# A change to a kernel

A Trainium2 kernel in Tile. Each change is traced through the code before it is run; then its result is given, and at the end why.

## The inputs

From the reference program:

~~~python
D_MODEL = 1024
BATCH = 1
SEQ = 1024
DEPTH = 1
HEAD_DIM = 64
N_Q_HEADS = 8
N_KV_HEADS = 2
Q_PER_KV = N_Q_HEADS // N_KV_HEADS
ATTN_WIDTH = N_Q_HEADS * HEAD_DIM
KV_WIDTH = N_KV_HEADS * HEAD_DIM
ROPE_PAIRS = HEAD_DIM // 4
ROPE_THETA = 10000.0
Q_BLOCK = 128
POOL_WINDOWS = (2, 4, 8, 16)
N_POOL_GROUPS = len(POOL_WINDOWS)
POOL_WIDTH = D_MODEL - ATTN_WIDTH
POOL_GROUP_DIM = POOL_WIDTH // N_POOL_GROUPS
MIX_WIDTH = ATTN_WIDTH + POOL_WIDTH
IN_WIDTH = ATTN_WIDTH + 2 * KV_WIDTH + POOL_WIDTH
D_FF = ((8 * D_MODEL // 3 + 255) // 256) * 256
GRID_W = 64
EPS = 1e-6
kernel_name = "hybrid_gqa_axialrope_multiscale_pool_swiglu"
_drawn_inputs = setup_inputs
def setup_inputs(seed: int = 0) -> dict:
    key = jax.random.key(seed)
    ks = jax.random.split(key, 14)
    f32 = jnp.float32
    def nrm(k, shape, fan_in):
        return jax.random.normal(k, shape, f32) * fan_in ** -0.5
    def gain(k, shape):
        return 1.0 + 0.05 * jax.random.normal(k, shape, f32)
    res_scale = (2 * DEPTH) ** -0.5
    return {
        "x": jax.random.normal(ks[0], (BATCH, SEQ, D_MODEL), f32),
        "norm1_g": gain(ks[1], (DEPTH, D_MODEL)),
        "w_in": nrm(ks[2], (DEPTH, D_MODEL, IN_WIDTH), D_MODEL),
        "q_norm_g": gain(ks[3], (DEPTH, HEAD_DIM)),
        "k_norm_g": gain(ks[4], (DEPTH, HEAD_DIM)),
        "pool_w": nrm(ks[5], (DEPTH, N_POOL_GROUPS, POOL_GROUP_DIM, POOL_GROUP_DIM), POOL_GROUP_DIM),
        "pool_b": 0.02 * jax.random.normal(ks[6], (DEPTH, N_POOL_GROUPS, POOL_GROUP_DIM), f32),
        "pool_scale": gain(ks[7], (DEPTH, POOL_WIDTH)),
        "w_out": nrm(ks[8], (DEPTH, MIX_WIDTH, D_MODEL), MIX_WIDTH) * res_scale,
        "norm2_g": gain(ks[9], (DEPTH, D_MODEL)),
        "w_gate": nrm(ks[10], (DEPTH, D_MODEL, D_FF), D_MODEL),
        "w_up": nrm(ks[11], (DEPTH, D_MODEL, D_FF), D_MODEL),
        "w_down": nrm(ks[12], (DEPTH, D_FF, D_MODEL), D_FF) * res_scale,
    }
def setup_inputs(seed=0):
    import zlib
    import numpy as np
    out = dict(_drawn_inputs(seed))
    spreads = {}
    factors = {'q_norm_g': 8.0, 'k_norm_g': 8.0, 'pool_b': 5.816, 'pool_scale': 2.678, 'norm2_g': 3.146}
    for name, (base, spread) in spreads.items():
        noise = np.random.default_rng([zlib.crc32(name.encode()), seed]).standard_normal(out[name].shape)
        drawn = base * np.exp(spread * noise) if base else spread * noise
        out[name] = __import__('jax').numpy.asarray(drawn.astype(out[name].dtype))
    for name, factor in factors.items():
        out[name] = (out[name] * factor).astype(out[name].dtype)
    return out
~~~

## The kernel

This version passes the check below. Parts that the changes do not touch are left out, as marked.

~~~python
from contextlib import ExitStack
import numpy as np
import concourse.bass as bass
import concourse.tile as tile
from concourse import mybir
from concourse.masks import make_identity
from concourse._compat import with_exitstack
F32 = mybir.dt.float32
F32R = mybir.dt.float32r
BF16 = mybir.dt.bfloat16
I32 = mybir.dt.int32
AF = mybir.ActivationFunctionType
ALU = mybir.AluOpType
AX = mybir.AxisListType.X
P = 128
S = 1024
D = 1024
NT = S // P
NK = D // P
HD = 64
NQ = 8
NKV = 2
AW = NQ * HD
KW = NKV * HD
PW = 512
NG = 4
WINDOWS = (2, 4, 8, 16)
FF = 2816
NF = FF // P
HALF = S // 2
GRID_W = 64
THETA = 10000.0
EPS = 1e-6
PAD = 8
EDGE = NG * 2 * PAD
NCONST = EDGE + 2 * NK + 2 * NG
PARTS = NK // 2
AHEAD = 2
NSLOT = 33
NRAW = 3
K = {
# ... lines 42 to 47 left out
KORDER = (4, 5, 6, 7, 0, 1, 2, 3)
def rope_tables():
    pairs = HD // 4
    pos = np.arange(S)
    row = (pos // GRID_W).astype(np.float32)
    col = (pos % GRID_W).astype(np.float32)
    inv = np.float32(THETA) ** (-np.arange(pairs, dtype=np.float32) / np.float32(pairs))
    ar = row[:, None] * inv[None, :]
    ac = col[:, None] * inv[None, :]
    cr, sr, cc, sc = np.cos(ar), np.sin(ar), np.cos(ac), np.sin(ac)
    cos = np.concatenate([cr, cr, cc, cc], axis=1)
    sin = np.concatenate([-sr, sr, -sc, sc], axis=1)
    return np.stack([cos, sin]).astype(np.float32)
def edge_counts():
    e = np.ones((NG, 2, PAD), np.float32)
    for g, w in enumerate(WINDOWS):
        h = w // 2
        for t in range(h):
            e[g, 0, t] = 1.0 / (t + h)
        for i in range(h - 1):
            e[g, 1, i] = 1.0 / (w - 1 - i)
    return e.reshape(-1)
def columns(v):
    return np.asarray(v).reshape(-1, P).T
def halves_swapped(v):
    return np.asarray(v).reshape(2, 2, HD // 4)[:, ::-1].reshape(-1)
def head_gains(inputs):
    rows = []
    for name in ("q_norm_g", "k_norm_g"):
        g = inputs[name][0]
        rows += [np.asarray(g), halves_swapped(g)]
    return np.ascontiguousarray(np.broadcast_to(np.concatenate(rows), (P, 4 * HD)))
def pack_constants(inputs):
    rows = np.broadcast_to(edge_counts(), (P, EDGE))
    cols = [columns(inputs[n][0]) for n in ("norm1_g", "norm2_g", "pool_b", "pool_scale")]
    return np.ascontiguousarray(np.concatenate([rows] + cols, axis=1))
class Nothing:
    def __getattr__(self, name):
        return self
    def __call__(self, *args, **kwargs):
        return self
    def __getitem__(self, key):
        return self
    def __enter__(self):
        return self
    def __exit__(self, *args):
        return False
class Job:
    def __init__(self, gen, ready, rank):
        self.gen, self.ready, self.rank, self.spec, self.done = gen, ready, rank, None, False
        self.need, self.cost, self.waits = float("inf"), 0.0, []
    def advance(self):
        self.spec = next(self.gen, None)
        self.done = self.spec is None
        if isinstance(self.spec, list):
            self.waits += [(job, self.cost) for job in self.spec]
        elif not self.done:
            self.cost += self.spec[1]
class Flow:
    LATENCY = 0.15
    DMA_LATENCY = 2.2
    DMA_RATE = 280e3
    def __init__(self, ranks, engines="ADG"):
        self.ranks, self.all, self.work = ranks, [], 0.0
        self.now = 0.0
        self.free = dict.fromkeys(engines, 0.0)
        self.jobs = []
        self.wire = 0.0
        self.held = {}
    def start(self, job):
        while isinstance(job.spec, list):
            if not all(d.done for d in job.spec):
                return float("inf")
            job.ready = max([job.ready] + [d.ready for d in job.spec])
            job.advance()
        return float("inf") if job.done else max(self.free[job.spec[0]], job.ready)
    def issue(self, limit):
        best, first = None, (float("inf"),)
# ... lines 126 to 131 left out
        at = first[-1]
# ... lines 133 to 139 left out
    def pump(self):
        while self.issue(self.now):
            pass
    def add(self, gen, after=None):
        rank = self.ranks[len(self.all)] if self.ranks else 0.0
        job = Job(gen, self.now + self.LATENCY if after is None else after, rank)
        self.all.append(job)
        job.advance()
        self.jobs.append(job)
        return job
    def finish(self, jobs):
        for job in jobs:
            while not job.done:
                if not self.issue(float("inf")) and not job.done:
                    raise RuntimeError("a job waits for one that is never issued")
            self.now = max(self.now, job.ready)
    def tensor(self, cost, *jobs):
        self.pump()
        self.finish(jobs)
        for job in jobs:
            job.need = min(job.need, self.work)
        self.now += cost
        self.work += cost
    def claim(self, name, count):
        held = self.held.setdefault(name, [])
        if len(held) >= count:
            jobs = [j for j in held if j is not None]
            job = min(jobs, key=lambda j: (not j.done, j.ready))
            self.finish([job])
            for j in (job, jobs[0]):
                j.need = min(j.need, self.work)
            held.remove(job)
        held.append(None)
    def roomier(self, a, b, count):
        def free(name):
            held = self.held.setdefault(name, [])
            if len(held) < count:
                return False, 0.0
            return min(((not j.done, j.ready) for j in held if j is not None), default=(True, float("inf")))
        return min(a, b, key=free)
    def hold(self, name, job):
        held = self.held[name]
        held[held.index(None)] = job
    def needs(self):
        for job in reversed(self.all):
            for other, before in job.waits:
                other.need = min(other.need, job.need - (job.cost - before))
        return [job.need - job.cost for job in self.all]
    def load(self, size, after=0.0):
        self.wire = max(self.wire, after) + size / self.DMA_RATE
        return self.wire + self.DMA_LATENCY
    def quicker(self, *ways):
        return min(ways, key=lambda w: self.free[w[0]] + w[1])
def act(n, extra=0.0):
    return "A", 0.1 + 0.00084 * n + extra
def dve(n):
    return "D", 0.07 + 0.00104 * n
def dve_fast(n):
    return "D", 0.07 + 0.00056 * n
def pool(n):
    return "G", 0.1 + 0.00215 * n
def pool_scale(n):
    return "G", 0.1 + 0.00098 * n
# ... lines 203 to 207 left out
):
    nc = tc.nc
    def sb(stack, name, bufs=1, side=None):
        return stack.enter_context(tc.tile_pool(name=name, bufs=bufs, side=side, reuse_waits="tile"))
# ... lines 212 to 214 left out
    ps1 = ctx.enter_context(tc.tile_pool(name="ps1", bufs=4, space=bass.MemoryType.PSUM))
    pairs = ExitStack()
    ps2 = pairs.enter_context(tc.tile_pool(name="ps2", bufs=2, space=bass.MemoryType.PSUM))
    const = sb(ctx, "const")
    small = sb(ctx, "small", bufs=2)
    ident = const.tile([P, P], F32, name="ident")
    if not isinstance(nc, Nothing):
        make_identity(nc, ident)
    warm = const.tile([P, 1], F32, name="warm")
    nc.vector.memset(warm, 0.0)
    nc.scalar.activation(warm, warm, AF.Exp)
    pk = const.tile([P, NCONST], F32, name="pk")
# ... lines 227 to 230 left out
    PASSES = ((0, 0), (0, 1), (1, 0))
    flow = Flow(ranks)
    def bank(dt=F32):
        flow.claim("b1", 4)
        return ps1.tile([P, 512], dt, tag="b1", name="b1")
    def bank2(dt=F32):
        flow.claim("b2", 2)
        return ps2.tile([P, 1024], dt, tag="b2", name="b2")
    def split(hi, lo, src, n, both=False):
        way = flow.quicker(act(n), dve_fast(n), pool_scale(n)) if both else act(n)
        yield way
        if way[0] == "A":
            nc.scalar.activation(hi, src, AF.Copy)
        elif way[0] == "D":
            nc.vector.tensor_copy(hi, src)
        else:
            nc.gpsimd.tensor_scalar(hi, src, 1.0, 1.0, op0=ALU.mult, op1=ALU.mult)
        if both:
            yield from combine(n, lo, src, hi.bitcast(F32), ALU.subtract)
        else:
            yield dve(n)
            nc.vector.tensor_tensor(lo, src, hi.bitcast(F32), op=ALU.subtract)
    def combine(n, dst, a, b, op):
        way = flow.quicker(dve(n), pool(n))
        yield way
        (nc.gpsimd if way[0] == "G" else nc.vector).tensor_tensor(dst, a, b, op=op)
    def rstd(ssq, count, n, r):
        ms = small.tile([P, n], F32, tag=f"ms{n}", name="ms")
        i = small.tile([P, n], I32, tag=f"ri{n}", name="ri")
        a = small.tile([P, n], F32, tag=f"ra{n}", name="ra")
# ... lines 261 to 274 left out
    qp = qp_pool.tile([P, NT, D], F32, name="qp")
    wk = sb(ctx, "wk", bufs=NSLOT)
    rawp = sb(ctx, "raw", bufs=NRAW)
    keys, values = ExitStack(), ExitStack()
    held = sb(values, "vv", side="right")
    vv = held.tile([P, NT, NKV, 2, HD], F32R, name="vv")
    identr = held.tile([P, P], F32R, name="identr")
    nc.vector.tensor_copy(identr, ident)
    fold = held.tile([P, 2, P], F32R, name="fold")
# ... lines 284 to 286 left out
    kT = sb(keys, "kT").tile([P, NKV, 2, S], F32R, name="kT")
    def work(dt=F32, n=D):
        return wk.tile([P, n], dt, tag="wk", name="wk")
    readers = []
    def fetch(view, src, n=D):
        raw = rawp.tile([P, n], F32, tag="raw", name="raw")
        nc.sync.dma_start(view(raw), src)
        old = readers[-NRAW] if len(readers) >= NRAW else None
        readers.append(None)
        after = 0.0 if old is None else old.ready
        return raw, flow.load(P * n * 4, after), len(readers) - 1
    def consume(token, job):
        readers[token] = job
        return job
    hs = [[[work(F32R) for _ in range(NK // 2)] for _ in range(2)] for _ in range(2)]
    def hT(a, k, c0, n):
        h, c = divmod(c0, HALF)
        o = (k % 2) * HALF + c
        return hs[a][h][k // 2][:, o:o + n]
# ... lines 306 to 321 left out
    def load_x(ts, pieces=1):
        n = D // pieces
        for t in ts:
            for i in range(pieces):
                nc.sync.dma_start(qp[:, t, i * n:(i + 1) * n], x2d[t * P:(t + 1) * P, i * n:(i + 1) * n])
                at = flow.load(P * n * 4)
                for k in range(i * n // P, (i + 1) * n // P):
                    x_at[t, k] = at
    rx = const.tile([P, NT], F32, name="rx")
    ssq1 = const.tile([P, NT], F32, name="ssq1")
    rx_job, x_turned = {}, {}
    def stats_x(ts):
        def squares():
            for t in ts:
                yield act(D, 0.1)
                nc.scalar.activation(work(), qp[:, t, :], AF.Square, accum_out=ssq1[:, t:t + 1])
            c = slice(ts[0], ts[-1] + 1)
            yield from rstd(ssq1[:, c], D, len(ts), rx[:, c])
        job = flow.add(squares(), max(x_at[t, NK - 1] for t in ts))
        for t in ts:
            rx_job[t] = job
# ... lines 343 to 345 left out
        def evacuate(hi, lo, pt, k):
            yield act(n, 0.05)
            nc.scalar.activation(hi, pt[:, :n], AF.Copy, scale=g1[:, k:k + 1])
            yield dve(n)
            nc.vector.scalar_tensor_tensor(lo, pt[:, :n], g1[:, k:k + 1], hi.bitcast(F32), op0=ALU.mult, op1=ALU.subtract)
# ... lines 351 to 372 left out
        def evacuate():
            r = rx[:, t:t + 1]
            yield [rx_job[t]]
            yield act(KW, 0.1)
            nc.scalar.activation(qp[:, t, AW:AW + KW], pk[:, 0:KW], AF.Copy, scale=r)
            pv = pk[:, KW:2 * KW].rearrange("p (h d) -> p h d", d=HD)
            hi, lo = vv[:, t, :, 0, :], vv[:, t, :, 1, :]
            yield act(KW, 0.1)
            nc.scalar.activation(hi, pv, AF.Copy, scale=r)
            yield dve(KW)
            nc.vector.scalar_tensor_tensor(lo, pv, r, hi.bitcast(F32), op0=ALU.mult, op1=ALU.subtract)
# ... lines 384 to 386 left out
    tabs = {}
    def tables(raw, gb):
        src = raw.rearrange("p (j t d) -> p j t d", j=2, d=HD)
        for i, sc in ((1, 1.0), (0, HD ** -0.5)):
            r = work().rearrange("p (j t d) -> p j t d", j=2, d=HD)
            for j in range(2):
                yield dve(512)
                nc.vector.scalar_tensor_tensor(
                    r[:, j], src[:, j], sc, gb[:, i, j, :].unsqueeze(1).to_broadcast([P, NT, HD]),
                    op0=ALU.mult, op1=ALU.mult)
            tabs[i] = r
    def load_tables():
        gb = work(n=4 * HD).rearrange("p (i j d) -> p i j d", i=2, d=HD)
        nc.sync.dma_start(gb.rearrange("p i j d -> p (i j d)"), gains)
        raw, at, tok = fetch(lambda v: v.rearrange("p (j t d) -> p j t d", j=2, d=HD), rope.rearrange("j (t p) d -> p j t d", p=P))
        return consume(tok, flow.add(tables(raw, gb), at))
    def swap_mult(dst, src, table, heads):
        q5 = src.rearrange("p (h r s e) -> p h r s e", r=2, s=2, e=E4)
        t5 = dst.rearrange("p (h r s e) -> p h r s e", r=2, s=2, e=E4)
        B = table.rearrange("p (r s e) -> p r s e", r=2, s=2)
        for s in range(2):
            yield from combine(
                heads * HD // 2, t5[:, :, :, s, :], q5[:, :, :, 1 - s, :],
                B[:, :, s, :].unsqueeze(1).to_broadcast([P, heads, 2, E4]), ALU.mult)
    def k_finish(t0, n):
        yield [kv_job[t] for t in range(t0, t0 + n)]
        ts = slice(t0, t0 + n)
        part = lambda i: qp[:, ts, AW + i * KW:AW + (i + 1) * KW]
        raw, sq, qn, t1 = (part(i) for i in range(4))
        h4 = lambda v: v.rearrange("p t (h d) -> p t h d", d=HD)
        m = n * NKV
        ssq = small.tile([P, m], F32, tag="hs", name="hs")
        r = small.tile([P, m], F32, tag="hr", name="hr")
# ... lines 420 to 427 left out
        B = tabs[1][:, 1, ts, :].rearrange("p t (r s e) -> p t r s e", r=2, s=2)
# ... lines 429 to 449 left out
            def evacuate(t, pt):
                yield act(512)
                nc.scalar.activation(
                    kT.rearrange("p h c s -> p (h c) s")[:, :, t * P:(t + 1) * P],
                    pt.bitcast(F32).rearrange("p (j s) -> p j s", s=P), AF.Copy)
# ... lines 455 to 458 left out
    def hv(v):
        return v.rearrange("p (h d) -> p h d", d=HD)
    def q_tile(t):
# ... lines 462 to 469 left out
        raw = qp[:, t, 0:AW]
        if t % 2 == 0:
            q_sums[t // 2] = [small.tile([P, 2, NQ], F32, tag=g, name=g) for g in ("qs", "qr")]
        ssq, r = q_sums[t // 2]
        def scaled():
            yield act(AW, 0.05)
            nc.scalar.activation(raw, pq, AF.Copy, scale=rx[:, t:t + 1])
            yield act(AW)
            nc.scalar.activation(pq, raw, AF.Square)
            yield dve(AW)
            nc.vector.tensor_reduce(ssq[:, t % 2], hv(pq), axis=AX, op=ALU.add)
        first = flow.add(scaled())
# ... lines 482 to 485 left out
            def root():
                yield [job for _, job in both]
                flat = lambda v: v.rearrange("p t h -> p (t h)")
                yield from rstd(flat(ssq), HD, 2 * NQ, flat(r))
# ... lines 490 to 492 left out
        yield
    def q_rotate(t, r, first):
        dst = qp[:, t, 0:AW]
        yield [first]
        w = work()
        qn, tmp = w[:, 0:AW], w[:, AW:D]
        yield from combine(AW, hv(qn), hv(dst), r.unsqueeze(2).to_broadcast([P, NQ, HD]), ALU.mult)
        yield from combine(AW, hv(dst), hv(qn), tabs[0][:, 0, t, :].unsqueeze(1).to_broadcast([P, NQ, HD]), ALU.mult)
        yield from swap_mult(tmp, qn, tabs[0][:, 1, t, :], NQ)
        yield from combine(AW, dst, dst, tmp, ALU.add)
# ... lines 503 to 505 left out
    def diagonals():
        dgs, ones = work(), work(n=P)
        nc.gpsimd.memset(ones, 1.0)
        def diagonal(t):
            yield [rx_job[t]]
            yield dve(P)
            nc.vector.tensor_scalar(dgs[:, t * P:(t + 1) * P], ident, rx[:, t:t + 1], None, op0=ALU.mult)
        dg_jobs.extend(flow.add(diagonal(t)) for t in range(NT))
        return dgs, ones
    def spread_r(dgs, ones):
        rb.append(work())
        for h in range(2):
            pr = bank()
            flow.tensor(0.86, *dg_jobs[4 * h:4 * h + 4])
            nc.tensor.matmul(pr, ones, dgs[:, h * HALF:(h + 1) * HALF], start=True, stop=True)
            def evacuate(h, pr):
                yield act(HALF)
                nc.scalar.activation(rb[0][:, h * HALF:(h + 1) * HALF], pr, AF.Copy)
            rb_jobs.append(flow.add(evacuate(h, pr)))
            flow.hold("b1", rb_jobs[-1])
# ... lines 526 to 540 left out
            def evacuate(h, pu):
                yield [rb_jobs[h]]
                yield dve(HALF)
                nc.vector.tensor_tensor(u[:, PAD + h * HALF:PAD + (h + 1) * HALF], pu, rb[0][:, h * HALF:(h + 1) * HALF], op=ALU.mult)
# ... lines 545 to 549 left out
    def windows(g, u, jobs):
# ... lines 551 to 563 left out
        for s, (c0, cn) in enumerate(((0, hw), (S - hw + 1, hw - 1))):
            if cn == 0:
                continue
            ec = small.tile([P, PAD], F32, tag="ec", name="ec")
# ... lines 568 to 573 left out
        yield from split(ph, pl, pooled, S, both=True)
    def load_pw():
        raw, at, tok = fetch(lambda v: v.rearrange("p (g d) -> p g d", d=P), pool_w[0].rearrange("g c d -> c g d"), NG * P)
        pw = work(F32R)
        return pw.rearrange("p (c g d) -> p c g d", c=2, d=P), consume(tok, flow.add(split(pw[:, 0:NG * P], pw[:, NG * P:], raw, NG * P), at))
    def pool_mix(g):
        flow.tensor(0, pooled_parts[g])
        ph, pl = us.pop(g)
        for h in range(2):
# ... lines 583 to 585 left out
            for i, (a, b) in enumerate(PASSES):
                nc.tensor.matmul(py, pw[:, a, g, :], (ph, pl)[b][:, cs], start=(i == 0), stop=(i == 2))
            def evacuate(h, py):
                yield dve(HALF)
                nc.vector.tensor_scalar(
                    qp[:, 4 * h:4 * h + 4, AW + g * P:AW + (g + 1) * P], py.rearrange("p (t s) -> p t s", s=P),
                    pb[:, g:g + 1], psc[:, g:g + 1], op0=ALU.add, op1=ALU.mult)
# ... lines 593 to 595 left out
    ssq2 = const.tile([P, 2, NT], F32, name="ssq2")
    wo, qT, pn, mix, po, pts, osb, attn_job = [], {}, {}, {}, {}, {}, {}, {}
    def load_wo():
        if len(wo) == NK:
            return
        k = len(wo)
        raw, at, tok = fetch(lambda v: v, w_out2[k * P:(k + 1) * P, :])
        hi, lo = work(F32R), work(F32R)
        wo.append((hi, lo, consume(tok, flow.add(split(hi, lo, raw, D, both=True), at))))
    def prep_q(t):
        qs = work(F32R).rearrange("p (h b d) -> p h b d", h=NQ, b=2)
        def parts():
            yield [q_job[t]]
            yield from split(qs[:, :, 0, :], qs[:, :, 1, :], qp[:, t, 0:AW].rearrange("p (h d) -> p h d", d=HD), AW, both=True)
        ready = flow.add(parts())
        dst = work(F32R)
        qT[t] = [dst]
        return ready, qs, dst
    def turn_q(t):
        ready, qs, dst = prepared[t]
        pt = bank2(F32R)
        flow.tensor(0.43, ready)
        for j in range(8):
            nc.tensor.transpose(pt[:, j * P:(j + 1) * P], qs[:, j].rearrange("p c d -> p (c d)"), identr)
        def evacuate():
            yield act(1024)
            nc.scalar.activation(dst, pt.bitcast(F32), AF.Copy)
        job = flow.add(evacuate())
        qT[t].append(job)
        flow.hold("b2", job)
    def prep_mix(t):
        mix[t] = [work(F32R).rearrange("p (k s) -> p k s", s=P) for _ in range(2)]
        def parts():
            yield list(mix_ready)
            yield from split(mix[t][0][:, 4:8, :].rearrange("p g s -> p (g s)"), mix[t][1][:, 4:8, :].rearrange("p g s -> p (g s)"), qp[:, t, AW:D], PW, both=True)
        attn_job[t] = [flow.add(parts())]
    sbank = {}
    def score_part(t, kv, i):
# ... lines 634 to 643 left out
        sm = small.tile([P, 1], F32, tag="sm", name="sm", bufs=4)
        def weigh():
            nm = small.tile([P, 1], F32, tag="nm", name="nm", bufs=4)
            yield dve(S)
            nc.vector.tensor_reduce(nm, s, axis=AX, op=ALU.max, negate=True)
            yield act(S, 0.15)
            nc.scalar.activation(pe, s, AF.Exp, bias=nm, accum_out=sm)
        def normalise(first):
            yield [first]
            rs = small.tile([P, 1], F32, tag="rsm", name="rsm", bufs=4)
            yield dve(1)
            nc.vector.reciprocal(rs, sm)
            yield pool_scale(S)
            nc.gpsimd.tensor_scalar(pe, pe, rs, 1.0, op0=ALU.mult, op1=ALU.mult)
        first = flow.add(weigh())
        flow.hold("b2", first)
        pn[t, h] = pe, flow.add(normalise(first))
    def trans(t, kv, c):
        pt = bank()
        for j in range(4):
            pe, job = pn[t, 4 * kv + j]
            flow.tensor(0.107, job)
            nc.tensor.transpose(pt[:, j * P:(j + 1) * P], pe[:, c * P:(c + 1) * P], ident)
        ps = work(F32R).rearrange("p (b s) -> p b s", b=2)
        job = flow.add(split(ps[:, 0], ps[:, 1], pt, 512))
        flow.hold("b1", job)
        pts[t, kv, c] = ps, job
    def av(t, kv, c):
        if c == 0:
            po[t, kv] = bank()
        vt = vv[:, c, kv].rearrange("p c d -> p (c d)")
        ps, job = pts.pop((t, kv, c))
        flow.tensor(0.43, job)
        for b in range(2):
            nc.tensor.matmul(po[t, kv], vt, ps[:, b], start=(c == 0 and b == 0), stop=(c == NT - 1 and b == 1))
        if c == NT - 1:
            o = work(F32R).rearrange("p (b s) -> p b s", b=2)
            osb[t, kv] = o, flow.add(split(o[:, 0], o[:, 1], po[t, kv], 512))
    def folded(t, kv):
        o, job = osb.pop((t, kv))
        pf = po.pop((t, kv))
        flow.tensor(0.43, job)
        for i, (j, b) in enumerate(((0, 0), (0, 1), (1, 0), (1, 1))):
            nc.tensor.matmul(pf[:, 0:2 * P], fold[:, j], o[:, b].rearrange("p (i j s) -> p i j s", j=2, s=P)[:, :, j, :], start=(i == 0), stop=(i == 3))
        m = [mix[t][b][:, 2 * kv:2 * kv + 2, :].rearrange("p g s -> p (g s)") for b in range(2)]
        job = flow.add(split(m[0], m[1], pf[:, 0:2 * P], 256))
        flow.hold("b1", job)
        attn_job[t].append(job)
    x2_job = {}
    class OutProj:
        def __init__(self, t, c, rows=None):
            self.t, self.c, self.i = t, c, 0
            self.cs = slice(c * 512, (c + 1) * 512)
            self.rows = rows
        def run(self, n):
            for _ in range(min(n, NK - self.i)):
                k = KORDER[self.i]
                if self.i == 0:
                    self.py = bank()
                    if self.rows is None:
                        self.xr, at, self.tok = fetch(lambda v: v, x2d[self.t * P:(self.t + 1) * P, self.cs], 512)
                    else:
                        self.xr, self.tok = self.rows[0][:, self.cs], self.rows[2]
                j = attn_job[self.t]
                flow.tensor(0.648, wo[k][2], *(j[:1] if k >= 4 else j[1 + k // 2:2 + k // 2]))
                for i, (a, b) in enumerate(PASSES):
                    nc.tensor.matmul(self.py, mix[self.t][a][:, k, :], wo[k][b][:, self.cs], start=(self.i == 0 and i == 0), stop=(self.i == NK - 1 and i == 2))
                self.i += 1
                if self.i == NK:
                    job = flow.add(self.close())
                    flow.hold("b1", job)
                    x2_job[self.t, self.c] = consume(self.tok, flow.add(self.squares(job)))
        def close(self):
            t = self.t
            yield dve(512)
            nc.vector.tensor_tensor(qp[:, t, self.cs], self.py, self.xr, op=ALU.add)
        def squares(self, job):
            yield [job]
            yield act(512, 0.1)
            nc.scalar.activation(self.xr, qp[:, self.t, self.cs], AF.Square, accum_out=ssq2[:, self.c, self.t:self.t + 1])
    def run(gen):
        for _ in gen:
            pass
    def weave(tiles, ts=None):
        turns = turn_x(ts) if ts else None
        for i, b in enumerate([b for g in [kv_tile(t) for t in tiles] for b in [g] * NK]):
            next(b, None)
            if turns and i % len(tiles) == 0:
                next(turns, None)
    units = [(t, kv) for t in range(NT) for kv in range(NKV)]
    parts = 8 * len(units)
    made = [0]
    prepared = {}
    def score_to(p):
        while made[0] <= min(p, parts - 1):
            m = made[0]
            t, i = divmod(m, 16)
            if i == K["next_prep"] and t + 1 < NT:
                prepared[t + 1] = prep_q(t + 1)
            score_part(*units[m // 8], m % 8)
            made[0] += 1
            if i == K["next_turn"] and t + 1 < NT:
                turn_q(t + 1)
    h2, x2n, x2n_job = {}, {}, {}
    late = {}
    def open_ffn():
        late["ps"] = ctx.enter_context(tc.tile_pool(name="ps3", bufs=4, space=bass.MemoryType.PSUM))
        late["ring"] = sb(ctx, "ring", bufs=AHEAD + 1)
    def open_silu():
        late["half"] = sb(ctx, "half", bufs=7, side="right")
        late["sums"] = work()
    def any_bank():
        name = flow.roomier("b1", "b3", 4)
        flow.claim(name, 4)
        return (ps1 if name == "b1" else late["ps"]).tile([P, 512], F32, tag=name, name=name), name
    def after(jobs):
        yield jobs
    def pieces(dt=F32R):
        return work(dt).rearrange("p (b s) -> p b s", b=2)
    def split_after(t, src, *waits):
        yield list(waits)
        yield from split(t[:, 0], t[:, 1], src, 512, both=True)
    def norm_rows(t0, n):
        r = small.tile([P, n], F32, tag="hr", name="hr")
        def scales():
            yield [x2_job[t, c] for t in range(t0, t0 + n) for c in range(2)]
            sq = small.tile([P, n], F32, tag="hs", name="hs")
            yield dve(1)
            nc.vector.tensor_tensor(sq, ssq2[:, 0, t0:t0 + n], ssq2[:, 1, t0:t0 + n], op=ALU.add)
            yield from rstd(sq, D, n, r)
        def scaled(first, i):
            yield [first]
            way = flow.quicker(act(D, 0.1), dve_fast(D), pool_scale(D))
            yield way
            dst, src, sc = x2n[t0 + i], qp[:, t0 + i, :], r[:, i:i + 1]
            if way[0] == "A":
                nc.scalar.activation(dst, src, AF.Copy, scale=sc)
            elif way[0] == "D":
                nc.vector.tensor_scalar(dst, src, sc, None, op0=ALU.mult)
            else:
                nc.gpsimd.tensor_scalar(dst, src, sc, 1.0, op0=ALU.mult, op1=ALU.mult)
        first = flow.add(scales())
        for i in range(n):
            x2n[t0 + i] = work()
            x2n_job[t0 + i] = flow.add(scaled(first, i))
    def turn_h(h, k):
        pt, name = any_bank()
        for i in range(4):
            flow.tensor(0.107, x2n_job[4 * h + i])
            nc.tensor.transpose(pt[:, i * P:(i + 1) * P], x2n[4 * h + i][:, k * P:(k + 1) * P], ident)
        dst = pieces()
        def evacuate():
            yield act(512, 0.05)
            nc.scalar.activation(dst[:, 0], pt, AF.Copy, scale=g2[:, k:k + 1])
            yield dve(512)
            nc.vector.scalar_tensor_tensor(dst[:, 1], pt, g2[:, k:k + 1], dst[:, 0].bitcast(F32), op0=ALU.mult, op1=ALU.subtract)
        h2[h, k] = dst, flow.add(evacuate())
        return pt, name, h2[h, k][1]
    def spare():
        i = late.setdefault("n", 0)
        late["n"] += 1
        if i % 2 == 0:
            late["spare"] = pieces(F32)
        return late["spare"][:, i % 2]
    t_split = {}
    def sums_of(i, p12, n12, job12, p22, n22, job22):
        j = i + PARTS
        t1, t2, t3, t4 = (spare() for _ in range(4))
        a, b = h2[0, i][0], h2[0, j][0]
        f32 = lambda v: v.bitcast(F32)
        def scaled():
            yield act(512, 0.05)
            nc.scalar.activation(t3, p12, AF.Copy, scale=g2[:, i:i + 1])
        def fused(dst, pt, k, minus, *waits):
            yield list(waits)
            yield dve(512)
            nc.vector.scalar_tensor_tensor(dst, pt, g2[:, k:k + 1], minus, op0=ALU.mult, op1=ALU.subtract)
        def then(dst, x, y, op, *waits):
            yield list(waits)
            yield from combine(512, dst, x, y, op)
        j1 = flow.add(fused(t1, p12, i, f32(a[:, 0]), job12, h2[0, i][1]))
        j3 = flow.add(scaled())
        flow.hold(n12, flow.add(after([j1, j3])))
        j1 = flow.add(then(t1, t1, f32(a[:, 1]), ALU.subtract, j1))
        j2 = flow.add(fused(t2, p22, j, t1, job22, j1))
        j3 = flow.add(fused(t3, p22, j, t3, job22, j3))
        flow.hold(n22, flow.add(after([j2, j3])))
        j4 = flow.add(then(t4, f32(b[:, 0]), t2, ALU.subtract, j2, h2[0, j][1]))
        j4 = flow.add(then(t4, t4, f32(b[:, 1]), ALU.add, j4))
        earlier = [job for p in range(2 * (i // 2)) for job in t_split[p]] if i < 3 else t_split[2]
        t_split[i] = []
        for name, t, job in (("T1", t1, j1), ("T2", t2, j2), ("T3", t3, j3), ("T4", t4, j4)):
            if name == "T4" and i == PARTS - 1:
                last_sum.append((t, job, earlier))
                continue
            dst = pieces()
            h2[name, i] = dst, flow.add(split_after(dst, t, job, *earlier))
            t_split[i].append(h2[name, i][1])
    last_sum = []
    def split_last(after):
        t, job, earlier = last_sum[0]
        dst = pieces()
        h2["T4", PARTS - 1] = dst, flow.add(split_after(dst, t, job, after, *earlier))
    def moving(name, i):
        if name[0] == "T":
            return h2[name, i]
        return h2[int(name[2]) - 1, i + NK // 2 * (int(name[1]) - 1)]
    STEADY = ("A11", "S1", "A12", "S2", "S3", "S4", "A22")
    FIRST = ("A11", "A12", "A21", "A22", "A11")
    blocks = [(kind, i) for i in range(NF // 2) for kind in "gu"]
    stream = [(b, name) for b in range(len(blocks)) for name in (FIRST if b == 0 else STEADY)]
    raws, ready, done = {}, [], {}
    at_step, steps, hooks_down = [0], {}, {}
    def fetch_half(b, j):
        if b < len(blocks) and len(raws.setdefault(b, [])) == j:
            kind, p = blocks[b]
            raws[b].append(fetch(
                lambda v: v.rearrange("p (k n) -> p k n", n=2 * P),
                (w_gate2 if kind == "g" else w_up2)[j * HALF:(j + 1) * HALF, 2 * p * P:2 * (p + 1) * P].rearrange("(k p) n -> p k n", p=P)))
    def make_operand(b, name):
        for j in range(2):
            fetch_half(b, j)
        (r0, at0, tok0), (r1, at1, tok1) = raws[b]
        r = [v.rearrange("p (k n) -> p k n", n=2 * P) for v in (r0, r1)]
        tile_ = late["ring"].tile([P, 2, PARTS, P], F32R, tag="ring", name="ring")
        hi, lo = tile_[:, 0], tile_[:, 1]
        a11, a21 = r[0][:, 0:PARTS, 0:P], r[0][:, 0:PARTS, P:]
        a12, a22 = r[1][:, 0:PARTS, 0:P], r[1][:, 0:PARTS, P:]
        n = PARTS * P
        made = done.setdefault(b, {})
        def third():
            yield [made["A11"]]
            yield from combine(n, a11, a11, a21, ALU.subtract)
        if name == "S1":
            made["sub"] = flow.add(third(), max(at0, flow.now + flow.LATENCY))
        def parts():
            src = {"A11": a11, "A12": a12, "A22": a22, "S3": a11}.get(name, a21)
            if name == "S3":
                yield [made["sub"]]
            elif name == "S1":
                yield [made["sub"]]
                yield from combine(n, a21, a21, a22, ALU.add)
            elif name == "S2":
                yield [made["sub"], made["S1"]]
                yield from combine(n, a21, a22, a11, ALU.subtract)
            elif name == "S4":
                yield [made["S2"]]
                yield from combine(n, a21, a12, a21, ALU.subtract)
            yield from split(hi, lo, src, n, both=True)
        job = flow.add(parts(), max(at0, at0 if name in ("A11", "S3") else at1, flow.now + flow.LATENCY))
        made[name] = job
        if name not in ("A12", "A22"):
            consume(tok0, job)
        if name not in ("A11", "S3"):
            consume(tok1, job)
        return tile_, job
    def prepare(n):
        while len(ready) < min(n, len(stream)):
            ready.append(make_operand(*stream[len(ready)]))
    def operand(name):
        n = at_step[0]
        for h in steps.pop(name, ()):
            h()
        assert stream[n][1] == name
        prepare(n + AHEAD + 1)
        at_step[0] += 1
        return ready[n]
    def product(bank_, w, name, start=True, stop=True):
        for i in range(PARTS):
            x, job = moving(name, i)
            flow.tensor(0.64, w[1], job)
            for j, (a, b) in enumerate(PASSES):
                nc.tensor.matmul(bank_, w[0][:, a, i], x[:, b], start=(start and i == 0 and j == 0), stop=(stop and i == PARTS - 1 and j == 2))
    silu, gated, g_job, users = {}, {}, {}, []
    def emit(b, q, psum, name, plus, *waits):
        kind, p = blocks[b]
        f, h = 2 * p + int(q[0]) - 1, int(q[1]) - 1
        if kind == "g":
            s = late["half"].tile([P, HALF], F32, tag="half", name="silu")
            def first():
                yield list(waits)
                if plus is None:
                    yield act(512)
                    nc.scalar.activation(s, psum, AF.Silu)
                else:
                    yield dve(512)
                    nc.vector.tensor_tensor(s, psum, plus, op=ALU.add)
            def second(job):
                yield [job]
                if plus is not None:
                    yield act(512)
                    nc.scalar.activation(s, s, AF.Silu)
            job = flow.add(first())
            silu[q] = s, flow.add(second(job))
        else:
            if q == "11":
                hi, lo = (lambda t: (t[:, 0], t[:, 1]))(pieces())
            else:
                hi, lo = (late["half"].tile([P, HALF], F32R, tag="half", name="g") for _ in range(2))
            gated[f, h] = hi, lo
            s, sjob = silu[q]
            def first():
                yield list(waits)
                yield dve(512)
                nc.vector.tensor_tensor(psum, psum, plus, op=ALU.add)
                yield [sjob]
                yield dve(512)
                nc.vector.tensor_tensor(s, psum, s, op=ALU.mult)
            def second(job):
                yield [job]
                yield from split(hi, lo, s, 512, both=True)
            job = flow.add(first())
            g_job[f, h] = flow.add(second(job))
        flow.hold(name, job)
        return job
    def copied(dst, psum, *waits):
        def gen():
            yield list(waits)
            yield act(512)
            nc.scalar.activation(dst, psum, AF.Copy)
        return flow.add(gen())
    def added(dst, a, psum, *waits):
        def gen():
            yield list(waits)
            yield dve(512)
            nc.vector.tensor_tensor(dst, psum, a, op=ALU.add)
        return flow.add(gen())
    def block(b, hooks):
        steps.update(hooks)
        u, x = late["sums"][:, 0:HALF], late["sums"][:, HALF:]
        def bank_of(name, moving_name):
            py, held = any_bank()
            product(py, operand(name), moving_name)
            return py, held
        b1, n1 = bank_of("A11", "B11")
        j1 = copied(u, b1, *users)
        flow.hold(n1, j1)
        b5, n5 = bank_of("S1", "T1")
        b2, n2 = bank_of("A12", "B21")
        e11 = emit(b, "11", b2, n2, u, j1)
        b6, n6 = bank_of("S2", "T2")
        j2 = added(u, u, b6, e11)
        flow.hold(n6, j2)
        j3 = added(x, u, b5, j2, *users)
        flow.hold(n5, j3)
        b7, n7 = bank_of("S3", "T3")
        j4 = added(u, u, b7, j3)
        e22 = emit(b, "22", b7, n7, x, j4)
        b3, n3 = bank_of("S4", "B22")
        e12 = emit(b, "12", b3, n3, x, j3)
        b4, n4 = bank_of("A22", "T4")
        users[:] = [e22, e12, emit(b, "21", b4, n4, u, j4)]
    def plain_tile(f, h, *fills):
        py, name = any_bank()
        for i, (n, fill) in enumerate(fills):
            prepare(n + 1)
            product(py, ready[n], f"B{stream[n][1][2]}{h + 1}", start=i == 0, stop=i == 1)
            prepare(fill)
        return emit(0, f"{f + 1}{h + 1}", py, name, None)
    wd, wd_raw = {}, {}
    def fetch_wd(f):
        wd_raw[f] = fetch(lambda v: v, w_down2[f * P:(f + 1) * P, :])
    def split_wd(f, c):
        raw, at, tok = wd_raw[f]
        t = pieces()
        wd[f, c] = t, consume(tok, flow.add(split(t[:, 0], t[:, 1], raw[:, c * 512:(c + 1) * 512], 512, both=True), at))
    def down(p, last):
        rows = (4, 5, 6, 7, 0, 1, 2, 3)
        for c in range(2):
            cs = slice(c * 512, (c + 1) * 512)
            banks = {}
            parts = [(t, f) for f in ((1, 0) if c == 0 else (0, 1)) for t in rows[:2]] + [(t, f) for t in rows[2:6] for f in range(2)] + [(t, f) for f in range(2) for t in rows[6:]]
            for n, (t, f) in enumerate(parts):
                start, stop = t not in banks, t in banks
                if start:
                    banks[t] = any_bank()
                py, name = banks[t]
                w, job = wd[2 * p + f, c]
                h, o = divmod(t * P, HALF)
                flow.tensor(0.64, job, g_job[2 * p + f, h])
                for i, (a, b) in enumerate(PASSES):
                    nc.tensor.matmul(py, gated[2 * p + f, h][a][:, o:o + P], w[:, b], start=(start and i == 0), stop=(stop and i == 2))
                if stop:
                    job = added(qp[:, t, cs], qp[:, t, cs], py)
                    flow.hold(name, job)
                    if last:
                        flow.finish([job])
                        nc.sync.dma_start(out2d[t * P:(t + 1) * P, cs], qp[:, t, cs])
                if n == 13 and c == 0:
                    split_wd(2 * p + 1, 1)
                for h in hooks_down.pop((c, n), ()):
                    h()
    def take_w(i):
        g = order[i]
        wus[g] = load_w(AW + 2 * KW + g * P, P, NK)
    def at(key, step):
        return K[key].count(step)
    ordered = tc.manual_schedule(engines=None)
    ordered.__enter__()
    nc.sync.dma_start(pk, packed)
    load_x([0], K["pieces"])
    wkv = load_w(AW, 2 * KW, 4, apart=True)
    load_x(range(1, NT))
    groups = K["groups"]
    run(turn_x(groups[0]))
    kf, tab_job = [], None
    for i, ts in enumerate(groups):
# ... lines 1051 to 1054 left out
        if i == K["tables"]:
            tab_job = load_tables()
        if i > 0 and ts[0] >= 4 and not kf:
            kf.append(flow.add(k_finish(0, 4)))
        weave(ts, groups[i + 1] if i + 1 < len(groups) else None)
    kf.append(flow.add(k_finish(4, 4)))
    pw, pw_job = load_pw()
# ... lines 1062 to 1064 left out
    for i, g in enumerate(order):
        for _ in pool_group(g):
            if at("spread", step):
                spread_r(dgs, ones)
            for w in range(2):
# ... lines 1070 to 1076 left out
            if step >= K["turn_k"]:
                next(kt, None)
            if at("wq", step):
                wq = load_w(0, AW, 2)
            step += 1
    step = 0
    for t in range(NT):
        for _ in q_tile(t):
            for w in range(2):
                if K["mix"][2 + w] == step:
                    run(pool_mix(order[2 + w]))
            if at("prep_q", step):
                prepared[0] = prep_q(0)
            if at("turn_q", step):
                turn_q(0)
            for _ in range(at("wo", step)):
                load_wo()
            for _ in range(at("score", step)):
                score_to(made[0])
            step += 1
# ... lines 1097 to 1100 left out
    for s in range(parts):
        (t, kv), c = units[s // 8], s % 8
        if c == 0:
            op = OutProj(t - 1, kv) if t > 0 else None
        if s + 1 < parts:
            trans(*units[(s + 1) // 8], (s + 1) % 8)
        score_to(s + K["lead"])
        if s + K["lead"] == parts:
            keys.close()
            pairs.close()
            open_ffn()
        if c == K["fold"] and s > 8:
            folded(*units[s // 8 - 1])
        if op:
            op.run(K["out"][c])
        for _ in range(at("wo2", s)):
            load_wo()
        if c == K["mix_c"] and kv == 1 and t + 1 < NT:
            prep_mix(t + 1)
        if s == parts - K["norm"]:
            norm_rows(0, 4)
            for j in range(2):
                fetch_half(0, j)
        av(t, kv, c)
    rows = fetch(lambda v: v, x2d[(NT - 1) * P:NT * P, :])
    ops = [OutProj(NT - 1, c, rows) for c in range(2)]
    prepare(AHEAD + 1)
    for i in range(6):
        for op in ops:
            op.run(1)
        if i == 1:
            folded(*units[-1])
        if i == 0:
            norm_rows(4, 3)
        if i > 1:
            flow.hold(*turn_h(0, i - 2)[1:])
    for op in ops:
        op.run(2)
    values.close()
    open_silu()
    norm_rows(7, 1)
    for k in range(4, NK):
        flow.hold(*turn_h(0, k)[1:])
    plain_tile(0, 0, (0, 4), (1, 4))
    plain_tile(1, 0, (2, 4), (3, 4))
    turned = [turn_h(1, k) for k in range(NK)]
    for i in range(PARTS):
        sums_of(i, *turned[i], *turned[i + PARTS])
    plain_tile(1, 1, (2, 5), (3, 6))
    split_last(plain_tile(0, 1, (1, 7), (4, 7)))
    at_step[0] = len(FIRST)
    def then(f, *args):
        return lambda: f(*args)
    for i in range(NF // 2):
        b = 2 * i
        up = [then(fetch_half, b + 1, 1), then(fetch_wd, 2 * i)]
        if i > 0:
            block(b, {"A11": [then(fetch_half, b + 1, 0)], "A22": up})
        else:
            for f in up:
                f()
        block(b + 1, {"S2": [then(split_wd, 2 * i, c) for c in range(2)], "A22": [then(fetch_wd, 2 * i + 1), then(split_wd, 2 * i + 1, 0)]})
        hooks_down[0, 2] = [then(fetch_half, b + 2, 0)]
        hooks_down[0, 4] = [then(fetch_half, b + 2, 1)]
        down(i, i + 1 == NF // 2)
    flow.finish(list(flow.jobs))
    ordered.__exit__(None, None, None)
    return flow
_INS = ['x', 'w_in', 'pool_w', 'w_out', 'w_gate', 'w_up', 'w_down']
_OUTS = [((1, S, D), 'float32')]
def kernel(**inputs):
    import concourse.bacc as _bacc
    from concourse.bass_utils import run_bass_kernel_spmd as _run
    nc = _bacc.Bacc("TRN2", target_bir_lowering=False, num_devices=1)
    arrays, args = {}, []
    given = [(name, np.ascontiguousarray(inputs[name])) for name in _INS]
    given += [("packed", pack_constants(inputs)), ("gains", head_gains(inputs)), ("rope", rope_tables())]
    for name, a in given:
        arrays[f"in_{name}_dram"] = a
        args.append(nc.dram_tensor(f"in_{name}_dram", a.shape, mybir.dt.from_np(a.dtype), kind="ExternalInput").ap())
    for i, (shape, dtype) in enumerate(_OUTS):
        args.append(nc.dram_tensor(f"out_{i}_dram", shape, mybir.dt.from_np(np.dtype(dtype)), kind="ExternalOutput").ap())
    best, ranks = (float("inf"), None), None
    for _ in range(K["rehearsals"]):
        flow = block_kernel(Nothing(), *[Nothing() for _ in args], ranks)
        best = min(best, (flow.now, ranks), key=lambda b: b[0])
# ... lines 1187 to 1192 left out
~~~

## The check

Each version is built for the chip and then run in the instruction-level simulator with its race detector on. The run must end, and the outputs must be finite and agree with the reference within bounds. A version can fail by a data race, a semaphore race, a deadlock, NaN or inf, wrong values, a read of memory that it has not written, or a refusal by the build. The simulator fills memory that was never written with NaN and refuses most reads of bytes that still belong to an earlier tile. Tile gives a tile its slot at its first write; tiles of one tag take their slots in the order in which the code first writes them, while other ready work may be reordered; a deadlock over slots is found when the kernel is built.

## Change 1, to the kernel above

~~~diff
--- before.py
+++ after.py
@@ -844,6 +844,8 @@
         t, job, earlier = last_sum[0]
         dst = pieces()
         h2["T4", PARTS - 1] = dst, flow.add(split_after(dst, t, job, after, *earlier))
+    def sums_split():
+        return [h2[f"T{t}", i][1] for t in range(1, 5) for i in range(PARTS)]
     def moving(name, i):
         if name[0] == "T":
             return h2[name, i]
@@ -851,7 +853,7 @@
     STEADY = ("A11", "S1", "A12", "S2", "S3", "S4", "A22")
     FIRST = ("A11", "A12", "A21", "A22", "A11")
     blocks = [(kind, i) for i in range(NF // 2) for kind in "gu"]
-    stream = [(b, name) for b in range(len(blocks)) for name in (FIRST if b == 0 else STEADY)]
+    stream = [(b, name) for b in range(len(blocks)) for name in (FIRST if b < 2 else STEADY)]
     raws, ready, done = {}, [], {}
     at_step, steps, hooks_down = [0], {}, {}
     def fetch_half(b, j):
@@ -936,7 +938,7 @@
             job = flow.add(first())
             silu[q] = s, flow.add(second(job))
         else:
-            if q == "11":
+            if q == ("12" if b == 1 else "11"):
                 hi, lo = (lambda t: (t[:, 0], t[:, 1]))(pieces())
             else:
                 hi, lo = (late["half"].tile([P, HALF], F32R, tag="half", name="g") for _ in range(2))
@@ -944,8 +946,9 @@
             s, sjob = silu[q]
             def first():
                 yield list(waits)
-                yield dve(512)
-                nc.vector.tensor_tensor(psum, psum, plus, op=ALU.add)
+                if plus is not None:
+                    yield dve(512)
+                    nc.vector.tensor_tensor(psum, psum, plus, op=ALU.add)
                 yield [sjob]
                 yield dve(512)
                 nc.vector.tensor_tensor(s, psum, s, op=ALU.mult)
@@ -993,20 +996,22 @@
         e12 = emit(b, "12", b3, n3, x, j3)
         b4, n4 = bank_of("A22", "T4")
         users[:] = [e22, e12, emit(b, "21", b4, n4, u, j4)]
-    def plain_tile(f, h, *fills):
+    def plain_tile(b, f, h, *fills):
         py, name = any_bank()
         for i, (n, fill) in enumerate(fills):
+            n, fill = n + b * len(FIRST), fill + b * len(FIRST)
             prepare(n + 1)
             product(py, ready[n], f"B{stream[n][1][2]}{h + 1}", start=i == 0, stop=i == 1)
             prepare(fill)
-        return emit(0, f"{f + 1}{h + 1}", py, name, None)
+        return emit(b, f"{f + 1}{h + 1}", py, name, None, *(sums_split() if b == 1 and f == 0 and h == 0 else ()))
     wd, wd_raw = {}, {}
     def fetch_wd(f):
         wd_raw[f] = fetch(lambda v: v, w_down2[f * P:(f + 1) * P, :])
     def split_wd(f, c):
         raw, at, tok = wd_raw[f]
         t = pieces()
-        wd[f, c] = t, consume(tok, flow.add(split(t[:, 0], t[:, 1], raw[:, c * 512:(c + 1) * 512], 512, both=True), at))
+        first = sums_split() if f < 2 and c + f < 2 else []
+        wd[f, c] = t, consume(tok, flow.add(split_after(t, raw[:, c * 512:(c + 1) * 512], *first), at))
     def down(p, last):
         rows = (4, 5, 6, 7, 0, 1, 2, 3)
         for c in range(2):
@@ -1141,14 +1146,13 @@
     norm_rows(7, 1)
     for k in range(4, NK):
         flow.hold(*turn_h(0, k)[1:])
-    plain_tile(0, 0, (0, 4), (1, 4))
-    plain_tile(1, 0, (2, 4), (3, 4))
+    plain_tile(0, 0, 0, (0, 4), (1, 4))
+    plain_tile(0, 1, 0, (2, 4), (3, 4))
     turned = [turn_h(1, k) for k in range(NK)]
     for i in range(PARTS):
         sums_of(i, *turned[i], *turned[i + PARTS])
-    plain_tile(1, 1, (2, 5), (3, 6))
-    split_last(plain_tile(0, 1, (1, 7), (4, 7)))
-    at_step[0] = len(FIRST)
+    plain_tile(0, 1, 1, (2, 5), (3, 6))
+    split_last(plain_tile(0, 0, 1, (1, 7), (4, 7)))
     def then(f, *args):
         return lambda: f(*args)
     for i in range(NF // 2):
@@ -1156,10 +1160,18 @@
         up = [then(fetch_half, b + 1, 1), then(fetch_wd, 2 * i)]
         if i > 0:
             block(b, {"A11": [then(fetch_half, b + 1, 0)], "A22": up})
+            block(b + 1, {"S2": [then(split_wd, 2 * i, c) for c in range(2)], "A22": [then(fetch_wd, 2 * i + 1), then(split_wd, 2 * i + 1, 0)]})
         else:
-            for f in up:
-                f()
-        block(b + 1, {"S2": [then(split_wd, 2 * i, c) for c in range(2)], "A22": [then(fetch_wd, 2 * i + 1), then(split_wd, 2 * i + 1, 0)]})
+            fetch_wd(0)
+            plain_tile(1, 0, 1, (0, 4), (1, 4))
+            plain_tile(1, 1, 1, (2, 4), (3, 4))
+            for c in range(2):
+                split_wd(0, c)
+            plain_tile(1, 1, 0, (2, 5), (3, 5))
+            fetch_wd(1)
+            split_wd(1, 0)
+            plain_tile(1, 0, 0, (1, 5), (4, 5))
+            at_step[0] = 2 * len(FIRST)
         hooks_down[0, 2] = [then(fetch_half, b + 2, 0)]
         hooks_down[0, 4] = [then(fetch_half, b + 2, 1)]
         down(i, i + 1 == NF // 2)
~~~

### Trace

1. The hunks, in order.
- `sums_split()`: new list of the 16 jobs `h2["T1".."T4", 0..3][1]`.
- `stream`: block 1 (up weights, pair 0) takes FIRST (5 operands) instead of STEADY; tags "ring" (`bufs=AHEAD + 1` = 3) and "raw" (3).
- `emit`, up branch: for b == 1 the "wk" tile goes to q = "12", the other three to tag "half" (7 slots); the PSUM add is skipped when `plus is None`.
- `plain_tile`: offset `b * 5` on `n` and `fill`; emit "11" of block 1 waits on `sums_split()`.
- `split_wd`: `split_after`, with waits on `sums_split()` for (0,0), (0,1), (1,0).
- Main code: block 1 becomes four plain tiles; `at_step[0] = 10`; `fetch_half(1, 1)` of `up` is no longer called for i = 0.

2. Indices and values. Stream 0..4 is block 0, 5..9 is block 1 (A11, A12, A21, A22, A11), 10 is block 2's A11, which meets `assert stream[n][1] == name` in `block(2)`. Calls: (1,0,1) uses n = 5, 6 with B12, B22, q "12"; (1,1,1) uses 7, 8, q "22"; (1,1,0) uses 7, 8 with B11, B21, q "21"; (1,0,0) uses 6 then 9, q "11". In `make_operand`, "A21" falls to the default `a21`, and FIRST has no S names, so raw weights stay unmodified. `start=i == 0, stop=i == 1` opens one group per fresh bank. All four `gated[f, h]` and `silu[q]` exist before `down(0)`. The sums match block 0's form.

3. Removed `fetch_half(1, 1)`. `split_last(plain_tile(0, 0, 1, (1, 7), (4, 7)))` calls `prepare(7)`, making operand 5, and `make_operand` runs `fetch_half(b, j)` for both j. Both halves are loaded. `h2["T4", 3]` is set by `split_last` before any `sums_split()` call, so the key exists.

4. Is a ring slot claimed while its holder still has a later reader? Tiles by order: 5, 6 made at `prepare(7)`. Tile "12": `prepare(6)`, product 5, `prepare(9)` makes 7 and 8. Live: 6, 7, 8 once product 5 ends; 7 takes the slot of 4 (last product already issued), 8 the slot of 5. Operand 9 is made at `prepare(10)` after the product on 7 in tile "21", the last read of 7; holders are 6 (read in "11"), 7, 8. Pools carry `reuse_waits="tile"`, slots come from the free pool, and block 0 with fills (2,5), (3,6), then (1,7) has the identical lifetimes: 4 takes the slot of 2 while 1 is live. Here 9 waits for the release of 7, whose matmuls are already on the TensorE queue. Three slots suffice.

5. Raw slots in block 1. Order of fetches: (1,0), (1,1), `fetch_wd(0)`, `fetch_wd(1)`, then hooks (2,0), (2,1). Before `fetch_wd(0)` the earlier tiles (0,0), (0,1) have their last readers in operands 4 and 3, already consumed by issued products, so a slot frees. At `fetch_wd(1)` the holders are (1,0), last read by operand 9; (1,1), last read by operand 8; wd0, read by `split_wd(0, c)`. Operand 8's split finished issue before product 8 in tile "22", so (1,1) can be released. `readers[-NRAW]` is the token of (1,0), set by `consume(tok0, job)`; it affects timing only. No cycle on the SP queue from this fetch.

6. Hooks in `down(0)`. Fetch (2,0) at n = 2: holders (1,0), wd0, wd1; (1,0) was released by operand 9, used in tile "11". Fetch (2,1) at n = 4: wd0 is released after `split_wd(0, 0)` and `(0, 1)`. The first was finished at n = 2 by `flow.tensor(0.64, job, ...)`; the second may be traced later but depends on no later DMA. wd1 stays until `split_wd(1, 1)` at n = 13, a compute job needing only a "wk" slot. Operands 10.. are made in `block(2)` after both fetches. This chain closes provided "wk" has room.

7. Tag "half", 7 slots. Four silu tiles are live from block 0. Tile "12": hi, lo in "wk"; its `second` frees silu "12": 3 live. Tile "22": +2 = 5, then −1 = 4. Tile "21": +2 = 6, −1 = 5. Tile "11": +2 = 7, −1 = 6. If "12" has not been split yet, the sequence is 4+2 = 6, 5, 7, 6, then 8 at "11"; but `second` of "12" was added far earlier and waits on no held-back job. Its trace can still lag under the ranks, since nothing in `plain_tile` finishes it. Emit "11" first waits for all 16 sum splits, its bank's product and one DVE step; "12" was added three tiles (about 15 µs of modelled time) earlier and is pumped at each `flow.tensor`. Overflow here is unlikely. `issue` is partly left out.

8. Tag "wk", 33 slots, at the entry of block 1. Live: `h2[0, k]` 8, `h2[1, k]` 8, T pieces up to 16, `spare` tiles (16 halves = 8 tiles, each freed when both halves are split). Steady state: B11 4 + B21 4 + B22 4 + T 16 = 28, sums 1 (first written in `block`), gated piece 1, wd 3 = 33, with (1,1) taking a slot freed after c = 0. The constant 33 is therefore exactly full in steady state, with B12 (`h2[1, 0..3]`) dead.

9. B12's lifetime in the passing code ended at `plain_tile(0, 1, ...)` of block 0, n = 4 with "B12": 16 h2 + 15 T + the spare holding t4 of i = 3 = 32, and `split_last(after)` holds the sixteenth T piece until that tile's emit. Earlier, with t3 and t4 sharing a spare, the peak is 16 + 15 + 1 or 2 = 33; sums is unwritten and holds no slot.

10. After the change B12 lives through product 7 of tile "22". At `split_last`: 16 h2 + 15 T + 1 spare = 32, the last T piece takes slot 33, then the spare frees: 32. The split needs no B12 release, so it completes. Gated "12" in "wk": 33. If it is traced before the T4 split: 32 + 1 = 33 and the T4 piece is the 34th, waiting for B12's release by product 7. That product needs operand 7's split, traced at the latest when the product is reached. If the T4 write sits ahead of that split on the same in-order queue, a cycle forms. The T4 job becomes ready after emit "12" of block 0, two products (about 5 µs) before gated "12" is ready, so T4 normally comes first; then the count peaks at 33 and holds.

11. The wd pieces. `split_wd(0, c)` is called after tile "22", so B12's last reads are issued: 33 − 4 = 29. The three pieces wait on `sums_split()`, so all spares are gone: 29 + 3 = 32, sums still unwritten until block 2; (1,1) makes 33. At block 2 the wd and gated pieces are freed. The budget holds.

12. Legality and races. `tensor_tensor(s, psum, s, mult)` has one PSUM input on VectorE; `yield [sjob]` orders it in trace after the silu write, and Tile adds the semaphores. `flow.hold(name, job)` keeps the bank until that read. `users` stays empty into block 2, where `u` and `x` are first written by `copied` and `added` before any read. No new space is allocated.

13. Weighing. Values, banks, ring and raw tags close. The remaining risk is a slot deadlock in "wk" or "half" under an unlucky rank order. The riskiest access is the gated "12" write at the 33rd slot; it is closed by the T4 split being released by `after` two products earlier, and the wd writes by `first = sums_split()`. The forecast is a pass, with deadlock as the possible alternative.

Verdict before the run: it passes the check (chance of passing: 66 in 100).

### Result

The version passed the check.

## Why change 1 passed

A near version deadlocked:

~~~text
DeadlockException: Deadlock detected!
Tile raw_5108 (needed by I-5109, InstDMACopy from kernel.py::293) is waiting for a slot of tag 'raw' (without tag= or offset=, a tile's tag is its name) of pool 'raw' (bufs=3); all of that tag's slots are held by raw_4930, raw_4984, raw_4995.
Tile g_4929 (needed by I-4958, InstTensorTensor from kernel.py::256) is waiting for a slot of tag 'half' of pool 'half' (bufs=7); all of that tag's slots are held by g_4841, g_4842, g_4881, g_4882, g_4928, silu_4583, silu_4616.
If the tiles on a line above must be live at the same time, raise bufs= for their tag or give some of them another tag.
  line 1200, in kernel: with tile.TileContext(nc) as tc:
~~~

From that version to this one:

~~~diff
--- before.py
+++ after.py
@@ -939,5 +939,5 @@
             silu[q] = s, flow.add(second(job))
         else:
-            if q == "11":
+            if q == ("12" if b == 1 else "11"):
                 hi, lo = (lambda t: (t[:, 0], t[:, 1]))(pieces())
             else:
~~~

The tightest place is tag "half" (`bufs=7`). The deciding rule, from the message and the code: a tag holds `bufs` live tiles, and silu tile `s` is released only after `split(hi, lo, s, 512, both=True)` has written both `hi` and `lo`.

Block 1 starts with four silu tiles live and emits in the order "12", "22", "21", "11". `if q == ("12" if b == 1 else "11")` sends the first pair to "wk" through `pieces()`, so one silu can free without taking a "half" slot: 4, 3, peak 5, 4, peak 6, 5, peak 7, 6.

The near version keeps `if q == "11"`, now the last tile: 4, peak 6, 5, peak 7, 6, and the third pair needs 8. The message matches: five `g` tiles (two pairs and `g_4928`) plus `silu_4583` and `silu_4616` fill seven slots, and `g_4929` waits. These are likely the `lo` of "21" and silus "11" and "21". Silu "21" needs that write, and "11" is likely ordered behind it. The `raw_5108` wait is likely a consequence.

The same `q == "11"` line is safe in the original kernel because `block` emits "11" first. That deadlock was found at build time, so no program was produced. The passing version on a chip: not run.

The trace in hindsight. Step 7 decided it: its count 3, 5, 4, 6, 5, 7, 6 for "half" is correct. Two details of steps 3 and 4 are false. Step 3, "calls `prepare(7)`, making operand 5", and step 4, "5, 6 made at `prepare(7)`": operand 5 and both halves of block 1 come from `prepare(6)` in `plain_tile(0, 1, 1, (2, 5), (3, 6))`; `prepare(7)` makes only operand 6. The conclusions of both steps stand. Step 8's "a slot freed after c = 0" is loose: `wd[2 * p, 0]` is last read at n = 13 of c = 0, the step at which `split_wd(2 * p + 1, 1)` is called, so the slot frees within c = 0; the count of 33 stands. Steps 7 and 10 rested on modelled timing and the partly left-out `issue` for the order of the "12" split and the T4 split. The pass settles both for this build: neither "half" nor "wk" deadlocked. Step 13 ranked "wk" riskiest; the near run failed on "half".

To carry over. When a change reorders the producers that share a pool tag, recount the live tiles in the new order, counting both outputs of a split as held before its source frees. A special case that keeps the first tile out of the tag must be recounted in the new order; moving it with whichever tile is now first is one cure.
